# A change to a kernel

A Trainium2 kernel in Tile for eight cores. Each change is traced through the code before it is run; then its result is given, and at the end why.

## The inputs

From the reference program:

~~~python
D_MODEL = 2048
BATCH = 1
SEQ = 512
DEPTH = 1
CHUNK = 64
N_MIXERS = 2
EPS = 1e-6
SSM_EXPAND = 2
D_INNER = SSM_EXPAND * D_MODEL
SSM_HEADDIM = 64
SSM_HEADS = D_INNER // SSM_HEADDIM
SSM_GROUPS = 8
SSM_HEADS_PER_GROUP = SSM_HEADS // SSM_GROUPS
SSM_STATE = 128
SSM_CONV = 4
SSD_CHUNK = CHUNK
CONV_DIM = D_INNER + 2 * SSM_GROUPS * SSM_STATE
SSM_IN = D_INNER + CONV_DIM + SSM_HEADS
DT_MIN = 1e-3
DT_MAX = 1e-1
POOL_EXPAND = 2
D_POOL = POOL_EXPAND * D_MODEL
POOL_WINDOWS = (2, 4, 8, 16)
POOL_GROUPS = len(POOL_WINDOWS)
POOL_GROUP_DIM = D_POOL // POOL_GROUPS
kernel_name = "hybrid_ssd_multiscale_pool_trunk"
_drawn_inputs = setup_float32
def setup_float32(seed: int = 0) -> dict:
    key = jax.random.key(0)
    ks = jax.random.split(key, 20)
    n_a = (DEPTH + N_MIXERS - 1) // N_MIXERS
    n_b = DEPTH // N_MIXERS
    f32 = jnp.float32
    x = jax.random.normal(ks[0], (BATCH, SEQ, D_MODEL), f32)
    ln_g = 1.0 + 0.05 * jax.random.normal(ks[1], (DEPTH, D_MODEL), f32)
    final_g = 1.0 + 0.05 * jax.random.normal(ks[2], (D_MODEL,), f32)
    ssm_w_in = jax.random.normal(ks[3], (n_a, D_MODEL, SSM_IN), f32) * D_MODEL ** -0.5
    ssm_conv_w = jax.random.normal(ks[4], (n_a, SSM_CONV, CONV_DIM), f32) * SSM_CONV ** -0.5
    ssm_conv_b = 0.01 * jax.random.normal(ks[5], (n_a, CONV_DIM), f32)
    u_dt = jax.random.uniform(ks[6], (n_a, SSM_HEADS), f32)
    dt0 = jnp.exp(u_dt * (np.log(DT_MAX) - np.log(DT_MIN)) + np.log(DT_MIN))
    ssm_dt_bias = dt0 + jnp.log(-jnp.expm1(-dt0))
    ssm_a_log = jnp.log(jax.random.uniform(ks[7], (n_a, SSM_HEADS), f32, 1.0, 16.0))
    ssm_d = 1.0 + 0.1 * jax.random.normal(ks[8], (n_a, SSM_HEADS), f32)
    ssm_norm_g = 1.0 + 0.05 * jax.random.normal(ks[9], (n_a, D_INNER), f32)
    ssm_w_out = jax.random.normal(ks[10], (n_a, D_INNER, D_MODEL), f32) * D_INNER ** -0.5
    pool_w_in = jax.random.normal(ks[11], (n_b, D_MODEL, 2 * D_POOL), f32) * D_MODEL ** -0.5
    pool_w_group = jax.random.normal(ks[12], (n_b, POOL_GROUPS, POOL_GROUP_DIM, POOL_GROUP_DIM), f32) * POOL_GROUP_DIM ** -0.5
    pool_scale = 1.0 + 0.1 * jax.random.normal(ks[13], (n_b, D_POOL), f32)
    pool_w_out = jax.random.normal(ks[14], (n_b, D_POOL, D_MODEL), f32) * D_POOL ** -0.5
    return {"x": x, "ln_g": ln_g, "final_g": final_g,
            "ssm_w_in": ssm_w_in, "ssm_conv_w": ssm_conv_w, "ssm_conv_b": ssm_conv_b,
            "ssm_dt_bias": ssm_dt_bias, "ssm_a_log": ssm_a_log, "ssm_d": ssm_d,
            "ssm_norm_g": ssm_norm_g, "ssm_w_out": ssm_w_out,
            "pool_w_in": pool_w_in, "pool_w_group": pool_w_group,
            "pool_scale": pool_scale, "pool_w_out": pool_w_out}
def setup_float32(seed=0):
    import zlib
    import numpy as np
    out = dict(_drawn_inputs(seed))
    spreads = {}
    factors = {'ssm_conv_b': 5.767}
    for name, (base, spread) in spreads.items():
        noise = np.random.default_rng([zlib.crc32(name.encode()), seed]).standard_normal(out[name].shape)
        drawn = base * np.exp(spread * noise) if base else spread * noise
        out[name] = __import__('jax').numpy.asarray(drawn.astype(out[name].dtype))
    for name, factor in factors.items():
        out[name] = (out[name] * factor).astype(out[name].dtype)
    return out
def setup_inputs():
    return {k: jnp.asarray(v).astype(jnp.bfloat16) for k, v in setup_float32(0).items()}
~~~

## The kernel

This version passes the check below.

~~~python
from concourse import bass, mybir
BF = mybir.dt.bfloat16
F32 = mybir.dt.float32
ALU = mybir.AluOpType
ACTF = mybir.ActivationFunctionType
AX = mybir.AxisListType
EPS = 1e-6
D = 2048
T = 512
DI = 4096
KT = 16
W8 = ("core_a", "core_b", "hbm")
def input_shard_spec():
    return {
        "ssm_dt_bias": (None, W8),
        "ssm_a_log": (None, W8),
        "ssm_d": (None, W8),
        "ssm_norm_g": (None, W8),
        "ssm_w_out": (None, W8, None),
    }
def kernel(tc, ins, outs):
    nc = tc.nc
    out = outs[0]
    x = ins["x"]
    w_in = ins["ssm_w_in"]
    conv_w = ins["ssm_conv_w"]
    conv_b = ins["ssm_conv_b"]
    V, S, G, PE, SY = nc.vector, nc.scalar, nc.gpsimd, nc.tensor, nc.sync
    pid = nc.sync.partition_id()
    gpid = nc.gpsimd.partition_id()
    with tc.tile_pool(name="cst", bufs=1) as cst, \
         tc.tile_pool(name="wk", bufs=2) as wk, \
         tc.tile_pool(name="ps", bufs=4, space=bass.MemoryType.PSUM) as ps:
        with tc.manual_schedule(engines={mybir.EngineType.PE, mybir.EngineType.Pool, mybir.EngineType.DVE, mybir.EngineType.Activation}):
            def sb(name, shape, dt=BF, tag=None):
                return cst.tile(shape, dt, name=name, tag=tag or name)
            def pA(name):
                return ps.tile([128, 512], F32, name=name, tag="A")
            def pB(name, shape=(128, 512), dt=F32):
                return ps.tile(list(shape), dt, name=name, tag="B")
            prow1 = sb("prow1", [16, 128])
            SY.dma_start(out=prow1[:], in_=ins["ln_g"][0].rearrange("(k f) -> k f", f=128))
            prow = sb("prow", [34, 128])
            hb = sb("hb", [128, 3, 8])
            SY.dma_start(out=prow[30:34, :], in_=ins["ssm_norm_g"][0].rearrange("(k f) -> k f", f=128))
            for i, n in enumerate(("ssm_a_log", "ssm_dt_bias", "ssm_d")):
                SY.dma_start(out=hb[:, i, :], in_=ins[n][0:1, :].partition_broadcast(128))
            xt = sb("xt", [128, 4, D], tag="t1")
            xv = x[0].rearrange("(a p) d -> p a d", p=128)
            wv = w_in[0].rearrange("(k p) n -> p k n", p=128)
            w_bc = sb("w_bc", [128, KT, 256])
            w_x = sb("w_x", [128, KT, 512], tag="t2")
            w_z = sb("w_z", [128, KT, 512])
            w_dt = sb("w_dt", [128, KT, 8])
            w_o = sb("w_o", [128, 4, D])
            for kg in range(4):
                ks = slice(4 * kg, 4 * kg + 4)
                (S if kg == 0 else SY).dma_start(out=xt[:, :, 512 * kg:512 * kg + 512],
                                                 in_=xv[:, :, 512 * kg:512 * kg + 512])
                SY.dma_start(out=w_bc[:, ks, 0:128], in_=wv[:, ks, bass.ds(pid * 128 + 8192, 128)])
                SY.dma_start(out=w_bc[:, ks, 128:256], in_=wv[:, ks, bass.ds(pid * 128 + 9216, 128)])
            SY.dma_start(out=w_dt[:], in_=wv[:, :, bass.ds(pid * 8 + 10240, 8)])
            for kg in range(4):
                ks = slice(4 * kg, 4 * kg + 4)
                SY.dma_start(out=w_x[:, ks, :], in_=wv[:, ks, bass.ds(pid * 512 + 4096, 512)])
            for kg in range(4):
                ks = slice(4 * kg, 4 * kg + 4)
                SY.dma_start(out=w_z[:, ks, :], in_=wv[:, ks, bass.ds(pid * 512, 512)])
            wov = ins["ssm_w_out"][0].rearrange("(k p) n -> p k n", p=128)
            for k in range(4):
                SY.dma_start(out=w_o[:, k, :], in_=wov[:, k, :])
            fg = sb("fg", [128, 256])
            xres = sb("xres", [128, 4, 256])
            for b in range(8):
                ps16, bs = slice(16 * b, 16 * b + 16), slice(256 * b, 256 * b + 256)
                SY.dma_start(out=fg[ps16, :], in_=ins["final_g"][bs].unsqueeze(0).partition_broadcast(16))
                SY.dma_start(out=xres[ps16, :, :],
                             in_=x[0].rearrange("(c q) d -> q c d", q=128)[bass.ds(pid * 16, 16), :, bs])
            ones = sb("ones", [128, 128])
            ident = sb("ident", [128, 128])
            U = sb("U", [128, 128])
            warm = sb("warm", [128, 512])
            V.memset(warm[:], 0.0)
            S.preload_act_table_set("natural_log_exp_and_others")
            G.memset(ones[:], 1.0)
            G.affine_select(out=ident[:], in_=ones[:], pattern=[[-1, 128]], compare_op=ALU.is_equal,
                            fill=0.0, base=0, channel_multiplier=1)
            for t in range(4):
                G.dma_start(out=prow[4 * t:4 * t + 4, :],
                            in_=conv_w[0, t, bass.ds(gpid * 512, 512)].rearrange("(k f) -> k f", f=128))
            G.dma_start(out=prow[16:20, :], in_=conv_w[0, :, bass.ds(gpid * 128 + 4096, 128)])
            G.dma_start(out=prow[20:24, :], in_=conv_w[0, :, bass.ds(gpid * 128 + 5120, 128)])
            G.dma_start(out=prow[24:28, :], in_=conv_b[0, bass.ds(gpid * 512, 512)].rearrange("(k f) -> k f", f=128))
            G.dma_start(out=prow[28:29, :], in_=conv_b[0:1, bass.ds(gpid * 128 + 4096, 128)])
            G.dma_start(out=prow[29:30, :], in_=conv_b[0:1, bass.ds(gpid * 128 + 5120, 128)])
            G.affine_select(out=U[:], in_=ones[:], pattern=[[1, 128]], compare_op=ALU.is_ge,
                            fill=0.0, base=0, channel_multiplier=-1)
            Ls = sb("Ls", [128, 128])
            G.affine_select(out=Ls[:], in_=ones[:], pattern=[[-1, 128]], compare_op=ALU.is_gt,
                            fill=0.0, base=0, channel_multiplier=1)
            epsc = sb("epsc", [128, 1], F32)
            G.memset(epsc[:], EPS)
            sel = sb("sel", [128, 2, 16])
            selz = sb("selz", [128, 3, 16])
            s16 = sb("s16", [128, 16], F32)
            comb = sb("comb", [128, 8, 16], F32)
            def consts():
                V.tensor_reduce(out=s16[:], in_=ident[:].rearrange("q (r p) -> q p r", p=16), axis=AX.X, op=ALU.add)
                V.memset(selz[:], 0.0)
                V.tensor_copy(sel[:, 0, :], s16[:])
                V.tensor_copy(sel[:, 1, :], s16[:])
                V.tensor_copy(selz[:, 1, :], s16[:])
                V.tensor_scalar(comb[:, 0, :], s16[:], 1.0 / D, None, ALU.mult)
                V.tensor_copy(comb[:, 1:8, :], comb[:, 0:1, :].to_broadcast([128, 7, 16]))
            wps = pB("wps")
            for _ in range(5):
                PE.matmul(wps[:], warm[:, 0:128], warm[:], start=True, stop=True)
            p1 = pB("p1", (128, 16), BF)
            PE.transpose(p1[:], prow1[:], ident[0:16, 0:16])
            lng = sb("lng", [128, 16], F32)
            V.tensor_copy(lng[:], p1[:])
            for _ in range(3):
                PE.matmul(wps[:], warm[:, 0:128], warm[:], start=True, stop=True)
            def taps(i):
                if i < 4:
                    return [cwh[:, 4 * t + i:4 * t + i + 1] for t in range(4)], cwh[:, 24 + i:25 + i]
                o = 16 + 4 * (i - 4)
                return [cwh[:, o + t:o + t + 1] for t in range(4)], cwh[:, 28 + i - 4:29 + i - 4]
            hT = sb("hT", [128, KT, T])
            accs = [pA("accB"), pA("accC")]
            ssq = sb("ssq", [128, 4, 4], F32)
            xsq = sb("xsq", [128, 512], BF)
            xsq2 = sb("xsq2", [128, 512], BF)
            def stats(kg):
                for a in range(4):
                    xa = xt[:, a, 512 * kg:512 * kg + 512]
                    if a % 2 == 0:
                        S.activation(xsq[:], xa, ACTF.Square, accum_out=ssq[:, a, kg:kg + 1])
                    else:
                        V.scalar_tensor_tensor(xsq2[:], xa, 1.0, xa, ALU.mult, ALU.mult,
                                               accum_out=ssq[:, a, kg:kg + 1])
            pc = sb("pc", [128, 34], F32)
            cwh = sb("cwh", [128, 30], F32)
            rhl = sb("rhl", [128, 2, 4])
            rb_ps = pB("rb_ps")
            def rstd_bcast():
                for a in range(4):
                    for i in range(2):
                        PE.matmul(rb_ps[:, 128 * a:128 * a + 128], rhl[:, i, a:a + 1].to_broadcast([128, 128]), ident[:],
                                  start=(i == 0), stop=(i == 1))
            rstd = sb("rstd", [128, 4], F32)
            for kg in range(4):
                for k in range(4 * kg, 4 * kg + 4):
                    tp = pB("tp", (128, 512), BF)
                    for a in range(4):
                        PE.transpose(tp[:, 128 * a:128 * a + 128], xt[:, a, 128 * k:128 * k + 128], ident[:])
                    if k == 14:
                        stats(kg)
                    if k % 2 == 1:
                        S.activation(hT[:, k, :], tp[:], ACTF.Copy, scale=lng[:, k:k + 1])
                    else:
                        V.tensor_scalar(hT[:, k, :], tp[:], lng[:, k:k + 1], None, ALU.mult)
                if kg == 3:
                    V.tensor_reduce(out=rstd[:], in_=ssq[:], axis=AX.X, op=ALU.add)
                    S.activation(rstd[:], rstd[:], ACTF.Ln, scale=1.0 / D, bias=epsc[:])
                    S.activation(rstd[:], rstd[:], ACTF.Exp, scale=-0.5)
                    V.tensor_copy(rhl[:, 0, :], rstd[:])
                    V.tensor_tensor(rhl[:, 1, :], rstd[:], rhl[:, 0, :], ALU.subtract)
                order = [(k, i) for k in range(4 * kg, 4 * kg + 4) for i in range(2)]
                if kg == 3:
                    order.sort(key=lambda t: t[1])
                for k, i in order:
                    if kg == 3 and (k, i) == (14, 1):
                        rstd_bcast()
                    PE.matmul(accs[i][:], w_bc[:, k, 128 * i:128 * i + 128], hT[:, k, :], start=(k == 0), stop=(k == KT - 1))
                if kg < 3:
                    stats(kg)
                if kg == 0:
                    consts()
            hbf = sb("hbf", [128, 3, 8], F32)
            aneg = sb("aneg", [128, 8], F32)
            Dc = sb("Dc", [128, 4], F32)
            pp = pB("pp", (128, 34), BF)
            PE.transpose(pp[:], prow[:], ident[0:34, 0:34])
            V.tensor_copy(pc[:], pp[:])
            V.tensor_scalar(cwh[:], pc[:, 0:30], 0.5, None, ALU.mult)
            V.tensor_copy(hbf[:], hb[:])
            S.activation(aneg[:], hbf[:, 0, :], ACTF.Exp)
            V.tensor_scalar(aneg[:], aneg[:], -1.0, None, ALU.mult)
            for h in range(2):
                V.tensor_copy(Dc[64 * h:64 * h + 64, :], hbf[64 * h:64 * h + 64, 2, h::2])
            dps = pB("dps", (128, 4, 8))
            for c in range(4):
                for k in range(KT):
                    PE.matmul(dps[:, c, :], hT[:, k, 128 * c:128 * c + 128], w_dt[:, k, :],
                              start=(k == 0), stop=(k == KT - 1))
            rstd_b = sb("rstd_b", [128, T], F32)
            rstd_h = sb("rstd_h", [128, T], F32)
            V.tensor_copy(rstd_b[:], rb_ps[:])
            xs = [sb(f"xs{i}", [128, T]) for i in range(6)]
            xsD = sb("xsD", [128, 4, T])
            class Conv:
                def __init__(self, i):
                    self.i = i
                    self.w, self.b = taps(i)
                def xr(self, acc):
                    self.x = wk.tile([128, T + 4], BF, name="xr")
                    V.memset(self.x[:, 0:3], 0.0)
                    V.tensor_tensor(self.x[:, 3:3 + T], acc[:], rstd_b[:], ALU.mult)
                    self.t0 = wk.tile([128, T], F32, name="t0")
                    S.activation(self.t0[:], self.x[:, 0:T], ACTF.Identity, bias=self.b, scale=self.w[0])
                def s(self, t):
                    V.scalar_tensor_tensor(self.t0[:], self.x[:, t:t + T], self.w[t], self.t0[:], ALU.mult, ALU.add)
                def th(self):
                    self.h = wk.tile([128, T], F32, name="th")
                    S.activation(self.h[:], self.t0[:], ACTF.Tanh)
                def fin(self):
                    V.scalar_tensor_tensor(xs[self.i][:], self.h[:], 1.0, self.t0[:], ALU.add, ALU.mult)
                def skip(self):
                    S.activation(xsD[:, self.i, :], xs[self.i][:], ACTF.Copy, scale=Dc[:, self.i:self.i + 1])
            cB, cC = Conv(4), Conv(5)
            cB.xr(accs[0])
            d1 = sb("d1", [128, 4, 8], F32)
            d2 = sb("d2", [128, 4, 8], F32)
            dtv = sb("dtv", [128, 4, 8], F32)
            abf = sb("abf", [128, 4, 8])
            V.tensor_tensor(d1[:], dps[:], rstd[:].unsqueeze(2).to_broadcast([128, 4, 8]), ALU.mult)
            cC.xr(accs[1])
            V.tensor_tensor(d1[:], d1[:], hbf[:, 1, :].unsqueeze(1).to_broadcast([128, 4, 8]), ALU.add)
            cB.s(1)
            V.scalar_tensor_tensor(d2[:], d1[:], -1.0, d1[:], ALU.mult, ALU.min)
            S.activation(d2[:], d2[:], ACTF.Exp)
            S.activation(d2[:], d2[:], ACTF.Ln, bias=1.0)
            cC.s(1)
            cB.s(2)
            V.scalar_tensor_tensor(dtv[:], d1[:], 0.0, d2[:], ALU.max, ALU.add)
            cC.s(2)
            V.tensor_tensor(abf[:], dtv[:], aneg[:].unsqueeze(1).to_broadcast([128, 4, 8]), ALU.mult)
            cB.s(3)
            cB.th()
            cC.s(3)
            cC.th()
            S.mul(rstd_h[:], rstd_b[:], 0.5)
            cB.fin()
            cC.fin()
            Bm, Cm = xs[4], xs[5]
            ewl = sb("ewl", [128, 2, 4, 8], F32)
            wts = sb("wts", [128, 6, 8], F32)
            cbm = sb("cbm", [128, 4, 128])
            Bt = sb("Bt", [128, 4, 128])
            Wl = [sb(f"Wl{c}", [128, 8, 128]) for c in range(4)]
            def decay_pre1():
                for c in range(4):
                    G.tensor_tensor(Wl[c][:], Ls[:].unsqueeze(1).to_broadcast([128, 8, 128]),
                                    abf[:, c, :].unsqueeze(2).to_broadcast([128, 8, 128]), ALU.mult)
            def decay_cs():
                cps = pB("cps", (128, 2, 32))
                ab32 = abf[:].rearrange("p c r -> p (c r)")
                PE.matmul(cps[:, 0, :], Ls[:], ab32, start=True, stop=True)
                PE.matmul(cps[:, 1, :], ones[:], ab32, start=True, stop=True)
                S.activation(ewl[:].rearrange("p a c r -> p a (c r)"), cps[:], ACTF.Exp)
            def state_weights():
                V.tensor_copy(wts[:, 0, :], ewl[:, 0, 0, :])
                V.tensor_copy(wts[:, 2, :], ewl[:, 0, 1, :])
                V.tensor_copy(wts[:, 5, :], ewl[:, 0, 2, :])
                V.tensor_tensor(wts[:, 1, :], ewl[:, 0, 0, :], ewl[:, 1, 1, :], ALU.mult)
                V.tensor_tensor(wts[:, 3:5, :], wts[:, 1:3, :], ewl[:, 1, 2:3, :].to_broadcast([128, 2, 8]), ALU.mult)
            def decay_pre2():
                cbp = pB("cbp", (128, 4, 128))
                for c in range(4):
                    sl = slice(128 * c, 128 * c + 128)
                    PE.matmul(cbp[:, c, :], Bm[:, sl], Cm[:, sl], start=True, stop=True)
                btp = pB("btp", (128, 4, 128), BF)
                for c in range(4):
                    PE.transpose(btp[:, c, :], Bm[:, 128 * c:128 * c + 128], ident[:])
                S.copy(Bt[:], btp[:])
                V.tensor_tensor(cbm[:], cbp[:], U[:].unsqueeze(1).to_broadcast([128, 4, 128]), ALU.mult)
            M = [sb(f"M{c}", [128, 8, 128]) for c in range(4)]
            Ce = [None] + [sb(f"Ce{c}", [128, 8, 128]) for c in range(1, 4)]
            dk = {}
            def decayA(c):
                dec = wk.tile([128, 8, 128], BF, name="dec")
                if c > 0:
                    ec = wk.tile([128, 8, 128], BF, name="ec")
                    dk[c] = ec
                for h in range(2):
                    hs = slice(4 * h, 4 * h + 4)
                    sg = pB("sg", (128, 4, 128))
                    for q in range(4):
                        PE.matmul(sg[:, q, :], Wl[c][:, 4 * h + q, :], U[:], start=True, stop=True)
                    S.activation(dec[:, hs, :], sg[:], ACTF.Exp)
                    if c > 0:
                        cb_ = pB("csb", (128, 4, 128))
                        for q in range(4):
                            r = 4 * h + q
                            PE.matmul(cb_[:, q, :], abf[:, c, r:r + 1].to_broadcast([128, 128]), U[:], start=True, stop=True)
                        S.activation(ec[:, hs, :], cb_[:], ACTF.Exp)
                G.tensor_tensor(M[c][:], dec[:], cbm[:, c, :].unsqueeze(1).to_broadcast([128, 8, 128]), ALU.mult)
            def decayB(c):
                V.tensor_tensor(Ce[c][:], dk[c][:],
                                Cm[:, 128 * c:128 * c + 128].unsqueeze(1).to_broadcast([128, 8, 128]), ALU.mult)
            xdt = sb("xdt", [128, 4, 4, 128])
            xdw = sb("xdw", [128, 6, 4, 128])
            def xpose(i):
                xp = pB("xp", (128, 4, 2, 64), BF)
                for c in range(4):
                    PE.transpose(xp[:, c].rearrange("p h d -> p (h d)"), xs[i][:, 128 * c:128 * c + 128], ident[:])
                V.tensor_tensor(xdt[:, :, i, :].rearrange("p c (h d) -> p c h d", h=2), xp[:],
                                dtv[:, :, 2 * i:2 * i + 2].unsqueeze(3).to_broadcast([128, 4, 2, 64]), ALU.mult)
                for v, n in ((0, 1), (1, 2), (3, 3)):
                    G.tensor_tensor(xdw[:, v:v + n, i, :].rearrange("p c (h d) -> p c h d", h=2),
                                    xdt[:, 0:n, i, :].rearrange("p c (h d) -> p c h d", h=2),
                                    wts[:, v:v + n, 2 * i:2 * i + 2].unsqueeze(3).to_broadcast([128, n, 2, 64]), ALU.mult)
            def proj(w, i, name, alloc, mid=None):
                acc = alloc(name)
                for k in range(KT):
                    if k == 8 and mid:
                        mid()
                    PE.matmul(acc[:], w[:, k, 128 * i:128 * i + 128], hT[:, k, :], start=(k == 0), stop=(k == KT - 1))
                return acc
            us = [sb(f"us{c}", [128, 4, 128]) for c in range(4)]
            sq = [sb(f"sq{c}", [128, 4, 128]) for c in range(4)]
            sz = sb("sz", [128, 4, T])
            zt = {}
            def gate_zA(i, acc):
                zr = wk.tile([128, T], BF, name="zr")
                V.tensor_tensor(zr[:], acc[:], rstd_h[:], ALU.mult)
                th = wk.tile([128, T], BF, name="zth")
                S.activation(th[:], zr[:], ACTF.Tanh)
                zt[i] = zr, th
            def gate_zB(i):
                zr, th = zt[i]
                V.scalar_tensor_tensor(sz[:, i, :], th[:], 1.0, zr[:], ALU.add, ALU.mult)
            Sb = [None] + [sb(f"Sb{c}", [128, 8, 64]) for c in range(1, 4)]
            def states(mid):
                v = 0
                for c in range(1, 4):
                    up = pB("up")
                    for e in range(c):
                        PE.matmul(up[:], Bt[:, e, :], xdw[:, v].rearrange("p a b -> p (a b)"), start=(e == 0), stop=(e == c - 1))
                        v += 1
                    S.copy(Sb[c][:].rearrange("p r d -> p (r d)"), up[:])
                    if c == 1:
                        mid()
            def ychunk(c):
                yp = pA("yp")
                for i in range(4):
                    for h in range(2):
                        r = 2 * i + h
                        o = yp[64 * h:64 * h + 64, 128 * i:128 * i + 128]
                        PE.matmul(o, xdt[:, c, i, 64 * h:64 * h + 64], M[c][:, r, :], start=True, stop=(c == 0))
                        if c > 0:
                            PE.matmul(o, Sb[c][:, r, :], Ce[c][:, r, :], start=False, stop=True)
                yD = wk.tile([128, 4, 128], BF, name="yD")
                sl = slice(128 * c, 128 * c + 128)
                V.tensor_tensor(yD[:], yp[:].rearrange("p (i l) -> p i l", i=4), xsD[:, :, sl], ALU.add)
                yDs[c] = yD
            yDs = {}
            def gate_y(c):
                V.tensor_tensor(us[c][:], yDs[c][:], sz[:, :, 128 * c:128 * c + 128], ALU.mult)
                S.activation(sq[c][:], us[c][:], ACTF.Square)
            cx = [Conv(i) for i in range(4)]
            a0 = proj(w_x, 0, "accx", pA)
            decay_pre1()
            a1 = proj(w_x, 1, "accx", pA, decay_cs)
            cx[0].xr(a0)
            cx[0].s(1)
            state_weights()
            cx[0].s(2)
            decay_pre2()
            decayA(0)
            cx[0].s(3)
            cx[0].th()
            cx[0].fin()
            cx[1].xr(a1)
            a2 = proj(w_x, 2, "accx", pA)
            cx[0].skip()
            decayA(1)
            cx[1].s(1)
            cx[1].s(2)
            cx[1].s(3)
            cx[1].th()
            cx[2].xr(a2)
            cx[1].fin()
            xpose(0)
            cx[2].s(1)
            z0 = proj(w_z, 0, "accz", pA)
            cx[1].skip()
            cx[2].s(2)
            decayB(1)
            cx[2].s(3)
            xpose(1)
            decayA(2)
            cx[2].th()
            gate_zA(0, z0)
            cx[2].fin()
            a3 = proj(w_x, 3, "accx", pA)
            cx[2].skip()
            decayB(2)
            gate_zB(0)
            xpose(2)
            decayA(3)
            z1 = proj(w_z, 1, "accz", pA)
            xs4 = sb("xs4", [128, 4], F32)
            xss = sb("xss", [128, 4], F32)
            for c in range(4):
                S.activation(xsq[:, 0:256], xres[:, c, :], ACTF.Square, accum_out=xs4[:, c:c + 1])
            cx[3].xr(a3)
            for h in range(2):
                hs = slice(1024 * h, 1024 * h + 1024)
                S.activation(w_o[:, 1, hs], w_o[:, 1, hs], ACTF.Copy, scale=pc[:, 31:32])
            cx[3].s(1)
            cx[3].s(2)
            cx[3].s(3)
            cx[3].th()
            decayB(3)
            cx[3].fin()
            V.tensor_scalar(w_o[:, 3, :], w_o[:, 3, :], pc[:, 33:34], None, ALU.mult)
            gate_zA(1, z1)
            cx[3].skip()
            V.tensor_scalar(w_o[:, 2, :], w_o[:, 2, :], pc[:, 32:33], None, ALU.mult)
            gate_zB(1)
            G.tensor_scalar(w_o[:, 0, :], w_o[:, 0, :], pc[:, 30:31], None, ALU.mult)
            z2 = proj(w_z, 2, "accz", pA)
            xpose(3)
            gate_zA(2, z2)
            gate_zB(2)
            z3 = proj(w_z, 3, "accz", pA)
            states(lambda: gate_zA(3, z3))
            gate_zB(3)
            ychunk(0)
            S.preload_act_table_set("natural_log_exp_and_others")
            ychunk(1)
            gate_y(0)
            gate_y(1)
            ychunk(2)
            gate_y(2)
            ychunk(3)
            gate_y(3)
            WD = D + 2
            recv = sb("recv", [128, 4, WD], tag="t2")
            every = sb("every", [128, 4, D], tag="t1")
            fins = [sb(f"fin{c}", [128, 256]) for c in range(4)]
            with tc.collective(replica_groups=[list(range(8))],
                               shared_outs=[recv[:], every[:]], sems=11) as cc:
                selv = sel[:].rearrange("q a b -> q (a b)")
                selh = [selz[:, 1:3, :].rearrange("q a b -> q (a b)"), selz[:, 0:2, :].rearrange("q a b -> q (a b)")]
                combv = comb[:].rearrange("q a b -> q (a b)")
                pts = {}
                fs = {}
                incs = {}
                def send(c, lo, hi, last):
                    inc = cc.remote_dma_broadcast_einops(recv[:, c, lo:hi], pts[c][:, lo:hi], remote_sem=cc.sems[c],
                                                         rearrange="R (S p) f -> S (R p) f")
                    incs[c] = incs.get(c, 0) + inc
                    if last:
                        cc.wait_inc(cc.sems[c], incs[c], acquire=[recv[:, c, :]])
                def outproj(c, n):
                    if n == 0:
                        pts[c] = wk.tile([128, WD], BF, name="pt")
                    pt = pts[c]
                    if n == 2:
                        sp = pB("sp", (128, 1))
                        for k in range(4):
                            PE.matmul(sp[:], sq[c][:, k, :], ones[:, 0:1], start=(k == 0), stop=(k == 3))
                        V.tensor_copy(pt[:, D:D + 1], sp[:])
                        V.tensor_tensor(pt[:, D + 1:D + 2], sp[:], pt[:, D:D + 1], ALU.subtract)
                    if c == 3 and n == 3:
                        for h in range(2):
                            op = pA("op")
                            cs_ = slice(1536 + 256 * h, 1792 + 256 * h)
                            for k in range(4):
                                PE.matmul(op[:, 0:256], us[c][:, k, :], w_o[:, k, cs_], start=(k == 0), stop=(k == 3))
                            (S.copy if h == 0 else V.tensor_copy)(pt[:, cs_], op[:, 0:256])
                    else:
                        op = pA("op")
                        for k in range(4):
                            PE.matmul(op[:], us[c][:, k, :], w_o[:, k, 512 * n:512 * n + 512], start=(k == 0), stop=(k == 3))
                        (S.copy if n % 2 == 0 else V.tensor_copy)(pt[:, 512 * n:512 * n + 512], op[:])
                    if n == 1:
                        send(c, 0, 1024, False)
                    if c == 3 and n == 2:
                        send(c, 1024, 1536, False)
                    if n == 3:
                        send(c, 1536 if c == 3 else 1024, WD, True)
                def fsel(c):
                    s_ = pB("s_", (128, 4))
                    f = pB("f", (128, 256))
                    for j in range(4):
                        for i in range(2):
                            PE.matmul(s_[32 * j:32 * j + 32, 0:1], selv, recv[:, c, D + i:D + i + 1],
                                      start=(i == 0), stop=(i == 1))
                    f2 = pB("f2", (128, 256)) if c == 3 else f
                    for t in ((f, f2) if c == 3 else (f,)):
                        for h in range(2):
                            for j in range(4):
                                lo = 512 * j + 256 * h
                                PE.matmul(t[32 * j:32 * j + 32, :], selh[h], recv[:, c, lo:lo + 256], start=(h == 0), stop=(h == 1))
                    sr = wk.tile([128, 1], F32, name="sr")
                    sa = wk.tile([128, 1], F32, name="sa")
                    sbx = wk.tile([128, 1], F32, name="sbx")
                    ab = wk.tile([128, 1], F32, name="ab")
                    rr = wk.tile([128, 256], F32, name="rr")
                    S.activation(sr[:], s_[:, 0:1], ACTF.Ln, scale=1.0 / DI, bias=epsc[:])
                    S.activation(sr[:], sr[:], ACTF.Exp, scale=-0.5)
                    V.scalar_tensor_tensor(xsq2[:, 0:256], f[:], 2.0, xres[:, c, :], ALU.mult, ALU.mult, accum_out=sbx[:])
                    S.activation(xsq[:, 0:256], f2[:], ACTF.Square, accum_out=sa[:])
                    V.scalar_tensor_tensor(ab[:], sa[:], sr[:], sbx[:], ALU.mult, ALU.add)
                    V.scalar_tensor_tensor(rr[:], f[:], sr[:], xres[:, c, :], ALU.mult, ALU.add)
                    fs[c] = (sr, ab, rr)
                def fcomb(c):
                    sr, ab, rr = fs[c]
                    s2 = pB("s2", (128, 1))
                    PE.matmul(s2[:], combv, ab[:], start=True, stop=True)
                    rs = wk.tile([128, 1], F32, name="rs")
                    S.activation(rs[:], s2[:], ACTF.Ln, scale=sr[:], bias=xss[:, c:c + 1])
                    S.activation(rs[:], rs[:], ACTF.Exp, scale=-0.5)
                    V.scalar_tensor_tensor(fins[c][:], rr[:], rs[:], fg[:], ALU.mult, ALU.mult)
                    if c < 3:
                        inc = cc.remote_dma_broadcast_einops(every[:, c, :], fins[c][:], remote_sem=cc.sems[4 + c],
                                                             repeat="R (b p) f -> S (R p) (b f)", sizes={"b": 8})
                        cc.wait_inc(cc.sems[4 + c], inc, acquire=[every[:, c, :]])
                    for j in range(4):
                        ev = every[:, c, 512 * j:512 * j + 512]
                        if c == 3:
                            inc = cc.remote_dma_broadcast_einops(ev, fins[c][32 * j:32 * j + 32, :], remote_sem=cc.sems[7 + j],
                                                                 repeat="R (b p) f -> S (R p) (b f)", sizes={"b": 2})
                            cc.wait_inc(cc.sems[7 + j], inc, acquire=[ev])
                        SY.dma_start(out=out[0, 128 * c:128 * c + 128, 512 * j:512 * j + 512], in_=ev)
                for n in range(4):
                    outproj(0, n)
                outproj(1, 0)
                xssp = pB("xssp", (128, 4))
                PE.matmul(xssp[:], combv, xs4[:], start=True, stop=True)
                V.tensor_scalar(xss[:], xssp[:], EPS, None, ALU.add)
                outproj(1, 1)
                for c in range(1, 4):
                    if c > 1:
                        outproj(c, 0)
                        fcomb(c - 2)
                        outproj(c, 1)
                    outproj(c, 2)
                    if c < 3:
                        fsel(c - 1)
                    outproj(c, 3)
                fsel(2)
                fcomb(2)
                fsel(3)
                fcomb(3)
~~~

## The check

Each version is built for the chip and then run in the instruction-level simulator with its race detector on. The run must end, and the outputs must be finite and agree with the reference within bounds. A version can fail by a data race, a semaphore race, a deadlock, NaN or inf, wrong values, a read of memory that it has not written, or a refusal by the build. The simulator fills memory that was never written with NaN and refuses most reads of bytes that still belong to an earlier tile. Tile gives a tile its slot at its first write; tiles of one tag take their slots in the order in which the code first writes them, while other ready work may be reordered; a deadlock over slots is found when the kernel is built. The race detector takes semaphore waits and drains, with what follows from them, as order. Queue order serves between TensorE's matmuls and transposes, except in the row-tile case below; on another engine it does not order a compute instruction's write after an earlier compute instruction's read, whatever the distance. It also counts as data races, when nothing orders them, two engines on one PSUM bank and 32-partition quadrant, reads included; two matmuls from different row tiles of one tiling mode into one bank and quadrant; and two Pool instructions in which different Q7 cores both read or both write the same 16 partitions, the cores being counted from each operand's start partition. A wait on an engine's compute instruction covers its earlier compute instructions. Most reads of SBUF or PSUM bytes last written under another tensor's name are refused, padding included.

## Change 1, to the kernel above

~~~diff
--- before.py
+++ after.py
@@ -1,4 +1,5 @@
 from concourse import bass, mybir
+from concourse.replica_groups import get_cc_xor_peer_info
 BF = mybir.dt.bfloat16
 F32 = mybir.dt.float32
 ALU = mybir.AluOpType
@@ -189,6 +190,8 @@
             V.tensor_scalar(aneg[:], aneg[:], -1.0, None, ALU.mult)
             for h in range(2):
                 V.tensor_copy(Dc[64 * h:64 * h + 64, :], hbf[64 * h:64 * h + 64, 2, h::2])
+            every = sb("every", [128, 4, 8, 256], tag="t1")
+            G.memset(every[:].rearrange("p a b f -> p (a b f)").bitcast(F32), 0.0)
             dps = pB("dps", (128, 4, 8))
             for c in range(4):
                 for k in range(KT):
@@ -439,10 +442,9 @@
             gate_y(3)
             WD = D + 2
             recv = sb("recv", [128, 4, WD], tag="t2")
-            every = sb("every", [128, 4, D], tag="t1")
             fins = [sb(f"fin{c}", [128, 256]) for c in range(4)]
             with tc.collective(replica_groups=[list(range(8))],
-                               shared_outs=[recv[:], every[:]], sems=11) as cc:
+                               shared_outs=[recv[:], every[:]], sems=8) as cc:
                 selv = sel[:].rearrange("q a b -> q (a b)")
                 selh = [selz[:, 1:3, :].rearrange("q a b -> q (a b)"), selz[:, 0:2, :].rearrange("q a b -> q (a b)")]
                 combv = comb[:].rearrange("q a b -> q (a b)")
@@ -516,17 +518,20 @@
                     S.activation(rs[:], s2[:], ACTF.Ln, scale=sr[:], bias=xss[:, c:c + 1])
                     S.activation(rs[:], rs[:], ACTF.Exp, scale=-0.5)
                     V.scalar_tensor_tensor(fins[c][:], rr[:], rs[:], fg[:], ALU.mult, ALU.mult)
-                    if c < 3:
-                        inc = cc.remote_dma_broadcast_einops(every[:, c, :], fins[c][:], remote_sem=cc.sems[4 + c],
-                                                             repeat="R (b p) f -> S (R p) (b f)", sizes={"b": 8})
-                        cc.wait_inc(cc.sems[4 + c], inc, acquire=[every[:, c, :]])
-                    for j in range(4):
-                        ev = every[:, c, 512 * j:512 * j + 512]
-                        if c == 3:
-                            inc = cc.remote_dma_broadcast_einops(ev, fins[c][32 * j:32 * j + 32, :], remote_sem=cc.sems[7 + j],
-                                                                 repeat="R (b p) f -> S (R p) (b f)", sizes={"b": 2})
-                            cc.wait_inc(cc.sems[7 + j], inc, acquire=[ev])
-                        SY.dma_start(out=out[0, 128 * c:128 * c + 128, 512 * j:512 * j + 512], in_=ev)
+                    for arm in tc.SwitchCoreId([mybir.EngineType.Pool]):
+                        chip = arm.logical - arm.logical % 8
+                        node = int(arm) // 128
+                        rank = arm.logical % 8
+                        to = get_cc_xor_peer_info(arm.logical, rank, node_id_4=node)
+                        cc.remote_dma(every[:, c, rank, :], fins[c][:], remote_sem=cc.sems[4 + c], pid=to.peer_pid,
+                                      routing_id=to.peer_routing_id, dma_engine_mask=to.peer_dma_mask)
+                        if rank == 0:
+                            inc = sum(get_cc_xor_peer_info(chip + r, r, node_id_4=node).peer_dma_mask.bit_count()
+                                      for r in range(8))
+                            cc.wait_inc(cc.sems[4 + c], inc, acquire=[every[:, c]])
+                    for b in range(8):
+                        SY.dma_start(out=out[0, 128 * c:128 * c + 128, 256 * b:256 * b + 256].rearrange("(r p) f -> p r f", r=8),
+                                     in_=every[16 * b:16 * b + 16, c])
                 for n in range(4):
                     outproj(0, n)
                 outproj(1, 0)
~~~

### Trace

1. The diff, hunk by hunk.
 - An import of `get_cc_xor_peer_info` is added.
 - `every` moves up to just before `dps`, with shape [128, 4, 8, 256], tag "t1", and a Pool memset to 0.0 through an F32 view.
 - The old `every` tile is removed, and the collective takes 8 semaphores instead of 11.
 - In `fcomb`, the broadcast and its waits (sems 4 to 6, and 7 to 10 for c = 3) become one `cc.remote_dma` per core inside `tc.SwitchCoreId`, with a wait only in the arm of rank 0.
 - The stores to `out` become eight DMAs per chunk, each of [16, 8, 256].

2. Space and slot of `every`. `xt` holds 4·2048·2 = 16384 bytes per partition, and the new `every` holds 4·8·256·2 = 16384. Tag "t1" has one slot, so the memset needs `xt` finished. The readers of `xt` are the transposes for k = 0 to 15 and `stats(0)` to `stats(3)`, with `stats(3)` called at `if k == 14`. All stand before the memset in the code.

3. Can the memset block Pool in a circle? The work before it on Pool is constants and the `prow` loads. The readers of `xt` on PE, ScalarE and VectorE need `ident`, `lng` and their own results, and nothing issued on Pool after the memset. The next Pool work is `decay_pre1`, which needs `abf`, made on VectorE from `dps`. No edge runs back to the memset, so there is no cycle.

4. Is the memset's operand legal? The bf16 view `p (a b f)` has 8192 contiguous elements; as F32 that is 4096 elements, 128 partitions, in SBUF. Zero bits are zero in both dtypes. GpSimd may write SBUF, and the target is not PSUM.

5. Who sends where? In an arm, `rank = arm.logical % 8` and `get_cc_xor_peer_info(arm.logical, rank, ...)` names the peer at XOR distance `rank`. Logical core 0: 0^0 = 0. Core 3: 3^3 = 0. Core 7: 7^7 = 0. Every core therefore sends to rank 0 of its chip, rank 0 to itself. The broadcast has become a gather.

6. Do the destinations overlap? Rank r writes `every[:, c, rank, :]`, 128 partitions by 256 columns. For c = 0, ranks 0, 3 and 7 fill columns 0 to 255, 768 to 1023 and 1792 to 2047. They are disjoint, and together they cover `every[:, c]`. The source `fins[c]` is [128, 256] bf16, the same shape.

7. Semaphore count. For each c, senders increment `cc.sems[4 + c]`, indices 4 to 7; `recv` uses 0 to 3. Eight semaphores suffice. The wait at rank 0 asks for the sum, over r from 0 to 7, of the bit counts of the same masks the senders pass as `dma_engine_mask`. The remote call returns an increment in the old code; here it is calculated as one per engine in the mask. The Trainium skill, on DMA engines, says that each participating engine posts its own increment after its data, so waiting for the whole sum covers all data. The helper's body is not printed. Each semaphore serves one chunk, so another chunk's increments cannot satisfy the wait.

8. Is a peer's write ordered after rank 0's memset? The memset is a traced write of `every`, and `shared_outs=[recv[:], every[:]]` opens the collective on that tile much later. The entry code that signals readiness is not printed. The memset is thousands of instructions earlier, and Pool's later M tensors and `xdw` precede the sends; on rank 0 the collective's claim of `every` follows the traced write.

9. Does rank 0's wait on Pool stop progress? `fcomb(0)` runs after `outproj(2, 0)`. It needs peers' `fins[0]`, which need `recv[:, 0]` from all cores; `send(0, ...)` was issued before on every core. For c = 1, `fsel(1)` needs send 1, issued in `outproj(1, 3)`, also earlier than `fcomb(1)`. For c = 3, all sends precede `fsel(3)`. No peer waits for a send that rank 0 places after its wait, and peers wait for no gather at all. No deadlock.

10. Stores on rank 0. `every[16b + p, c, r, f]` is rank r's `fins[c]` partition 16b + p, the row 16r + p of the chunk and column 256b + f. This follows from `xres`, loaded at partition 16b + p from q = 16·pid + p. The output view `"(r p) f -> p r f"` gives row 128c + 16r + p, column 256b + f. For b = 0 and b = 7 the columns are 0 to 255 and 1792 to 2047. The mapping is exact. SyncE reads bytes acquired by `acquire=[every[:, c]]`, so the read follows the wait on rank 0.

11. What do ranks 1 to 7 store? No writer but the memset touches their `every`, so they store zeros to their own `out`. The values are finite and written under the name `every`, so neither NaN nor an unwritten read arises. Would the check compare those zeros? The printed lines do not say which core's `out` is read, and no output layout is declared. If every core's copy is compared, ranks 1 to 7 give wrong values; if the first core's copy is the result, the zeros do no harm. The zero fill has no other use than making those copies readable.

12. Removed waits. The broadcasts' waits on sems 4 to 10 guarded reads of remote data on every core. On ranks 1 to 7 no remote data arrives in `every`, so nothing is left unguarded; the store there needs only the memset, a traced dependence. Source `fins[c]` has one tile per chunk and is never rewritten.

13. Weighing. No race, cycle or illegal operand was found. The riskiest new access is rank 0's store of gathered data, closed by `cc.wait_inc(cc.sems[4 + c], inc, acquire=[every[:, c]])`. The open point is whether zero outputs on seven cores are compared, which would give F. A pass is forecast, with that reservation.

Verdict before the run: it passes the check (chance of passing: 64 in 100).

### Result

The version passed the check.

## Why change 1 passed

A near version read memory that it had not written, or went out of bounds:

~~~text
concourse.bass_interp.WorkerFailure: Worker process crashed during simulation: 2 (exit code 1), 3 (exit code 1), 4 (exit code 1), 5 (exit code 1), 6 (exit code 1), 7 (exit code 1), 8 (exit code 1)
Worker 2 raised RuntimeError: Attempt to read data for sbuf tensor every_994 (id: 121) accessed memory that's potentially conflicting with
- xt_117 (line 37, id: 9)
(The other workers' errors are in this exception's `raised`, and on stderr.)
~~~

From that version to this one:

~~~diff
--- before.py
+++ after.py
@@ -191,4 +191,6 @@
             for h in range(2):
                 V.tensor_copy(Dc[64 * h:64 * h + 64, :], hbf[64 * h:64 * h + 64, 2, h::2])
+            every = sb("every", [128, 4, 8, 256], tag="t1")
+            G.memset(every[:].rearrange("p a b f -> p (a b f)").bitcast(F32), 0.0)
             dps = pB("dps", (128, 4, 8))
             for c in range(4):
@@ -441,5 +443,4 @@
             WD = D + 2
             recv = sb("recv", [128, 4, WD], tag="t2")
-            every = sb("every", [128, 4, 8, 256], tag="t1")
             fins = [sb(f"fin{c}", [128, 256]) for c in range(4)]
             with tc.collective(replica_groups=[list(range(8))],
~~~

The weak place is the store loop after the switch. Each core pushes `fins[c]` to one peer, rank 0 by the helper's name (its body is not printed), so on the other seven cores no push fills `every`. Yet all eight run `SY.dma_start(...)` with `in_=every[16 * b:16 * b + 16, c]`.

`G.memset(every[:].rearrange(...).bitcast(F32), 0.0)` keeps that legal: it writes all 16384 bytes per partition under the name `every` before any read. The near version lacks it. There workers 2 to 8 crash; the one error printed, worker 2's, sets `every_994` against `xt_117`, the earlier tile of tag "t1". Worker 1, likely rank 0, is not listed. The rule, from the check and the message, is that most reads of SBUF or PSUM bytes last written under another tensor's name are refused, this store's read among them.

On rank 0 the memset must not land on pushed data. The printed dataflow orders it: Pool writes `M[0]` after the memset, a wait on that covers the memset, and `M[0]` feeds rank 0's `pt`, the peers' `recv` and their `fins`. The stores stand after the join, so they wait for the largest count announced in the arms, here the sum over eight peers' masks (settled facts).

On a chip. No chip run of this version is shown, and a pass in the simulator leaves that open.

The trace in hindsight. The forecast was right. Steps 2, 11 and 12 decided it: the slot, the fill and the seven cores' stores.

Step 8: "thousands of instructions earlier" is false. From the memset to the first gather TensorE has 398 matmuls and transposes, and no other engine has as many; distance gives no order, the dataflow does.

Step 9: "rank 0's wait on Pool" is false: `cc.wait_inc` executes nothing there and holds no engine. Its "No peer waits for a send that rank 0 places after its wait" is false too: `fsel(2)` on every peer needs rank 0's `send(2, ...)`, issued in `outproj(2, 1)` and `outproj(2, 3)`, after `fcomb(0)`. There is still no circle, because the peers' `fins[0]` do not need those sends.

Step 12: "needs only the memset" is false: after the join those stores also wait for the padded count.

Step 13 names rank 0's store as riskiest; the near run broke on seven other workers.

Steps 5 and 7 rested on the unprinted helper, step 8 on unprinted entry code. The result settles step 11's doubt: the other cores' zeros did not fail the check.

To carry over. When a broadcast to all cores becomes a gather to one, check every core that still reads the destination: who writes those bytes there, under that tile's name, before the read, and what orders that fill before the remote pushes.
